# A change to a kernel

A Trainium2 kernel in Tile. Each change is traced through the code before it is run; then its result is given, and at the end why.

## The inputs

From the reference program:

~~~python
D_MODEL = 1024
BATCH = 1
SEQ = 1024
DEPTH = 1
RW_HEADS = 8
RW_HEAD_DIM = 64
RW_DIM = RW_HEADS * RW_HEAD_DIM
RW_DECAY_LORA = 64
RW_A_LORA = 64
RW_GATE_LORA = 128
RW_SIZES = (RW_DIM, RW_DIM, RW_DIM, RW_DECAY_LORA, RW_A_LORA, RW_GATE_LORA)
RW_COLS = 3 * RW_DIM + RW_DECAY_LORA + RW_A_LORA + RW_GATE_LORA
RW_GN_EPS = 64e-5
DSA_HEADS = 8
DSA_LATENT = 128
DSA_Q_DIM = DSA_HEADS * DSA_LATENT
IDX_HEADS = 4
IDX_DIM = 64
TOPK_MAX = 256
Q_BLOCK = 128
REL_BUCKETS = 32
REL_MAX_DIST = 128
IN_SIZES = (RW_COLS, DSA_Q_DIM, DSA_LATENT, IDX_HEADS * IDX_DIM, IDX_DIM, IDX_HEADS, D_MODEL, D_MODEL)
IN_COLS = RW_COLS + DSA_Q_DIM + DSA_LATENT + IDX_HEADS * IDX_DIM + IDX_DIM + IDX_HEADS + 2 * D_MODEL
PEER_HEADS = 8
PEER_N_KEYS = 128
PEER_N_EXPERTS = PEER_N_KEYS * PEER_N_KEYS
PEER_KEY_DIM = 128
PEER_HALF = PEER_KEY_DIM // 2
PEER_TOPK = 16
PEER_CHUNK = 128
LN_EPS = 1e-5
DEEPNORM_ALPHA = (2.0 * DEPTH) ** 0.25
DEEPNORM_BETA = (8.0 * DEPTH) ** -0.25
~~~

The reference program's inputs, by name, type and shape:

~~~text
x: float32 [1, 1024, 1024]
c: float32 [1, 1024]
w_ada: float32 [1, 1024, 6144]
b_ada: float32 [1, 6144]
w_in: float32 [1, 1024, 5316]
rw_mu: float32 [1, 1792]
rw_w0: float32 [1, 512]
rw_w2: float32 [1, 64, 512]
rw_a0: float32 [1, 512]
rw_a2: float32 [1, 64, 512]
rw_g2: float32 [1, 128, 512]
rw_k_k: float32 [1, 512]
rw_k_a: float32 [1, 512]
rw_r_k: float32 [1, 8, 64]
rw_gn_g: float32 [1, 512]
rw_gn_b: float32 [1, 512]
dsa_kv_g: float32 [1, 128]
idx_k_g: float32 [1, 64]
idx_k_b: float32 [1, 64]
rel_bias: float32 [32, 8]
w_br_a: float32 [1, 512, 1024]
w_br_b: float32 [1, 1024, 1024]
w_out: float32 [1, 1024, 1024]
ln1_g: float32 [1, 1024]
ln1_b: float32 [1, 1024]
peer_wq: float32 [1, 1024, 1024]
peer_keys: float32 [1, 8, 2, 128, 64]
peer_u: float32 [1, 16384, 1024]
peer_v: float32 [1, 16384, 1024]
ln2_g: float32 [1, 1024]
ln2_b: float32 [1, 1024]
~~~

## The kernel

This version passes the check below. Parts that the changes do not touch are left out, as marked.

~~~python
import math
from contextlib import ExitStack, nullcontext
import numpy as np
import concourse.bass as bass
import concourse.tile as tile
from concourse import mybir
F32 = mybir.dt.float32
F32R = mybir.dt.float32r
BF = mybir.dt.bfloat16
I32 = mybir.dt.int32
U32 = mybir.dt.uint32
AF = mybir.ActivationFunctionType
OP = mybir.AluOpType
AX = mybir.AxisListType
PSUM = bass.MemoryType.PSUM
# ... lines 16 to 20 left out
GB = 3
RB = 2
WB = 3
EXTRA = 10
ALB = 2
AB = 12
LAG = 4
EARLY = 128
M1 = 3
J0 = 4
JF = 0
TAIL = 0
REUSE = "tile"
ONV = (2, 7)
MODV = 6
MIDDLE = 300
MWB = 3
PA = 2
SQ = 6
# ... lines 40 to 46 stand in the diff
NG = 3
TD = NG * 128
DN = 1024 - TD
CUT = 384
PAIRS = 3
BIG = 1.0e30
NEG = -3.0e38
# ... lines 54 to 58 left out
_COLS = {}
def _t5_bucket(n):
    n = np.maximum(n, 0)
    nf = np.maximum(n, 1).astype(np.float32)
    large = 16 + (np.log(nf / np.float32(16)) / np.float32(math.log(128 / 16)) * np.float32(16)).astype(np.int32)
    return np.where(n < 16, n, np.minimum(large, 31))
def _consts():
    parts, at = [], 0
    def add(name, m):
        nonlocal at
        m = np.asarray(m, np.float32)
        full = np.zeros((128, m.shape[1]), np.float32)
        full[: m.shape[0]] = m
        parts.append(full)
        _COLS[name] = (at, m.shape[1])
        at += m.shape[1]
    r = np.arange(128)
# ... lines 76 to 81 left out
    add("smask", np.where(t < 64, (s % 64) < (t % 64), (s % 64) <= (t % 64)))
    t64 = np.arange(64)[None, :]
# ... lines 84 to 86 left out
        add(f"lev{l}", (s6 // (2 * m) == t64 // (2 * m)) & (s6 % (2 * m) < m) & (t64 % (2 * m) >= m))
    add("id64", s % 64 == t64)
    add("blk", same)
    add("cen", np.eye(128) - same / 64.0)
    exp = np.zeros((8, 4, 128))
    for p in range(4):
# ... lines 93 to 104 stand in the diff
    more[:, 1024:1152] = np.eye(128)
    more[:, 1152:1280] = t
# ... lines 107 to 112 stand in the diff
PC = {}
def _pc():
    at = 0
    for name, n in (("mu", 14), ("a0", 4), ("kk", 4), ("ka", 4), ("rk", 4), ("gng", 4), ("gnb", 4),
                    ("cT", 8), ("bada", 48), ("ln1g", 8), ("ln1b", 8)):
        PC[name] = (at, n)
        at += n
    return at
NPC = _pc()
RW = {"kvg": (0, 128), "ikg": (128, 64), "ikb": (192, 64),
      "ln1g": (256, 1024), "ln1b": (1280, 1024), "ln2g": (2304, 1024), "ln2b": (3328, 1024),
      "bada": (4352, 6144), "gng": (10496, 512)}
def layout(i):
    f = lambda n: np.asarray(i[n], dtype=np.float32)
    cc = np.ascontiguousarray
# ... lines 128 to 137 left out
    def coltiles(m):
        return cc(np.stack([ktile(m[:, j:j + 128]) for j in range(0, m.shape[1], 128)]))
# ... lines 140 to 143 left out
    out["wz"] = np.concatenate([coltiles(m) for m in (rw, q, ga, gb)])
    out["wkvx"] = ktile(np.concatenate([kv, ki, wi, np.zeros((1024, 60), np.float32), qi], 1))
# ... lines 146 to 152 left out
    out["pc"] = cc(np.concatenate(cols, 1))
    out["rows"] = cc(np.concatenate([f("dsa_kv_g")[0], f("idx_k_g")[0], f("idx_k_b")[0],
# ... lines 155 to 175 left out
def body(tc, a, out, dbg=None, ntiles=8, mark=lambda s: None):
# ... lines 177 to 181 left out
    gp = pool("gp", 1)
# ... lines 183 to 185 left out
    stg = p1.enter_context(tc.tile_pool(reuse_waits=REUSE, name="stg", bufs=2))
    cst = p1.enter_context(tc.tile_pool(reuse_waits=REUSE, name="cst", bufs=1))
    def pacc():
        return banks[0].tile([128, 512], F32, name="acc", bufs=2)
# ... lines 190 to 195 left out
    mm = nc.tensor.matmul
    V, A, G = nc.vector, nc.scalar, nc.gpsimd
    copy = lambda o, i, **k: A.activation(o, i, AF.Copy, **k)
    pc = cst.tile([128, NPC], F32, name="pc")
    nc.sync.dma_start(pc, a["pc"])
    def col(name, j=0, n=1):
        at, _ = PC[name]
# ... lines 203 to 218 left out
    def mod_slice(k, t, sd):
        pm = prw()
        parts = 9 - MODV
        acc = sd.tile([128, parts, 256], F32, name="macc", bufs=2)
# ... lines 223 to 234 left out
    def mod_rest(mp):
# ... lines 236 to 241 left out
        for g in range(4):
            accs[g] = mp.tile([128, 1024], F32, name="macc", bufs=2)
            for n in range(2):
                part = accs[g][:, n * 512:n * 512 + 512]
                for k in range(0, 8, 2):
                    wt = mp.tile([128, 2, 512], F32, name="mw", bufs=MWB)
                    at = (2 + g) * 1024 + n * 512
# ... lines 249 to 254 left out
                yield
# ... lines 256 to 260 left out
        yield
# ... lines 262 to 268 left out
        nc.tensor.transpose(pm[0:24, 0:128], modc[:, 24:48], ident)
        nc.tensor.transpose(pm[0:16, 128:256], aln, ident)
        rows = mp.tile([128, 256], F32, name="mrows")
        copy(rows[0:24, 0:128], pm[0:24, 0:128])
        copy(rows[0:16, 128:256], pm[0:16, 128:256])
        nc.sync.dma_start(modD[0:24], rows[0:24, 0:128])
        nc.sync.dma_start(modD[24:40], rows[0:16, 128:256])
        yield
    modD = tc.dram_tile([40, 128], F32, name="modD")
    def mod_row(dst, n):
        src = modD[8 * n:8 * n + 8, :].rearrange("a b -> (a b)")[None, :]
        nc.sync.dma_start(dst, src.to_broadcast([128, 1024]))
    C = cst.tile([128, NC_COLS], F32, name="C")
    def con(name, lo=0, hi=None, part=slice(0, 128)):
        at, n = _COLS[name]
        return C[part, at + lo: at + (n if hi is None else hi)]
    def rowb(dst, name, parts=128):
        at, n = RW[name]
        nc.sync.dma_start(dst, a["rows"][0:1, at:at + n].to_broadcast([parts, n]))
    ident, iota = (base.tile([128, 128], F32, name=n) for n in ("ident", "iota"))
    ranks = base.tile([128, 3, 16], BF, name="ranks")
    eps_ln = base.tile([128, 1], F32, name="eps_ln")
    omu = cst.tile([128, 14], F32, name="omu")
    ha0, oka = (cst.tile([128, 4], F32, name=n) for n in ("ha0", "oka"))
    aln = cst.tile([128, 16], F32, name="aln")
    pre_b = cst.tile([128, 640], BF, name="pre_b")
# ... lines 295 to 300 stand in the diff
        nc.sync.dma_start(ident, a["more"][:, 1024:1152])
        nc.sync.dma_start(C, a["consts"])
        V.memset(eps_ln, LN_EPS)
        V.memset(eps_gn, GN_EPS)
        V.tensor_copy(ident_b, ident)
        V.tensor_scalar(omu, col("mu", 0, 14), -1.0, 1.0, op0=OP.mult, op1=OP.add)
# ... lines 307 to 309 left out
        nc.sync.dma_start(ind8.rearrange("p a b -> p (a b)"), a["more"][:, 1328:1360])
        V.memset(pre_b, 1.0)
        pre = stg.tile([128, 512], F32, name="zs")
        nc.sync.dma_start(pre[:, 0:128], a["more"][:, 0:128])
        V.tensor_copy(pre_b[:, 0:128], pre[:, 0:128])
        nc.sync.dma_start(iota, a["more"][:, 1152:1280])
        rowb(gnx.rearrange("p a b -> p (a b)"), "gng", 8)
        V.tensor_tensor(gnx, gnx, spread(), op=OP.mult)
        more = stg.tile([128, 512], F32, name="zs")
# ... lines 319 to 327 stand in the diff
        pb = ptp()
# ... lines 329 to 341 stand in the diff
    wix = cst.tile([128, 8, 4], F32, name="wix")
    carry = cst.tile([128, 14], F32, name="carry")
    V.memset(carry, 0.0)
    ST = cst.tile([128, 4, 64], F32, name="ST")
    V.memset(ST, 0.0)
    def split_w(src, n):
        parts = []
        for c in range(0, n, 512):
            raw = wts.tile([128, 512], F32, name="wraw")
            nc.sync.dma_start(raw, src[:, c:c + 512])
            hi = wts.tile([128, 512], F32R, name="whi", bufs=3)
            lo = wts.tile([128, 512], F32R, name="wlo", bufs=3)
            copy(hi, raw)
            G.tensor_tensor(lo, raw, hi.bitcast(F32), op=OP.subtract)
# ... lines 356 to 367 left out
    gaD, gbD, qD, qiD, yaD, ybD, mbD, sgD, rwD, bvD, glD = ({} for _ in range(11))
    for H in range(2):
        rwD[H] = tc.dram_tile([4 // NP, 5, NP, 128, 512], F32, name=f"rwD{H}")
        bvD[H] = tc.dram_tile([4, 128, 512], F32, name=f"bvD{H}")
        glD[H] = tc.dram_tile([128, 512], F32, name=f"glD{H}")
        sgD[H] = tc.dram_tile([4, 128, 512], F32, name=f"sgD{H}")
        qD[H] = tc.dram_tile([8, 128, 512], F32, name=f"qD{H}")
        qiD[H] = tc.dram_tile([2, 2, 128, 512], F32R, name=f"qiD{H}")
        gaD[H] = tc.dram_tile([8, 128, 512], F32, name=f"gaD{H}")
        gbD[H] = tc.dram_tile([8, 128, 512], F32, name=f"gbD{H}")
        mbD[H] = tc.dram_tile([8, 128, 512], F32, name=f"mbD{H}")
        yaD[H] = tc.dram_tile([4, 128, 512], F32, name=f"yaD{H}")
        ybD[H] = tc.dram_tile([8, 128, 512], F32, name=f"ybD{H}")
    xaD = [tc.dram_tile([128, 1024], F32, name=f"xaD{i}") for i in range(NG)]
    h2D = [tc.dram_tile([128, 1024], F32, name=f"h2D{i}") for i in range(NG)]
    xaT = tc.dram_tile([128, 8, DN], F32, name="xaT")
    def split_act(hi, lo, src):
        ins = copy(hi, src)
        return ins, V.tensor_tensor(lo, src, hi.bitcast(F32), op=OP.subtract)
    def tanh_half(dst, src, bias=0.0):
        A.activation(dst, src, AF.Tanh, scale=0.5, bias=bias)
        G.tensor_scalar(dst, dst, 0.5, 0.5, op0=OP.mult, op1=OP.add)
    def h_slice(H, k, hi, lo, xt=None):
# ... lines 391 to 394 left out
    def kv_index(H, act_of, zp, after=lambda: None):
# ... lines 396 to 426 left out
        A.activation(sm, sm, AF.Sqrt, bias=eps_ln)
# ... lines 428 to 446 left out
    def zphase1(H, hh, zp, side, pace):
# ... lines 448 to 476 left out
        for p in range(4):
            pl = pacc()
# ... lines 479 to 490 left out
            pl = pacc()
# ... lines 492 to 525 left out
    def zphase2(H, act, js, side=iter(())):
        for j in js:
# ... lines 528 to 531 left out
            if j < 22:
                A.activation(zs, pt, AF.Copy, scale=-(128 ** -0.5))
                dst = qD[H][j - 14]
            else:
                A.activation(zs, pt, AF.Tanh, scale=0.5)
                dst = (gaD if j < 30 else gbD)[H][(j - 22) % 8]
            nc.sync.dma_start(dst, zs)
    anchors = [[], [], []]
    def rwkv(i, hf, rp, yp, ys):
        H, tt = divmod(i, 4)
# ... lines 542 to 565 left out
        pr = rp.tile([128, U, 3, 64], F32, name="pr")
# ... lines 567 to 584 left out
        at, x, m, qq = bb, r, kp, kk
# ... lines 586 to 591 left out
        V.tensor_tensor(w, at, lev(0), op=OP.mult)
# ... lines 593 to 620 left out
        bt = ed[:, 0:2 * W].rearrange("p (e a b) -> p e a b", e=2, a=U)
# ... lines 622 to 674 left out
    def staggered(gens, lag):
        live, n = [], 0
        while gens or live:
            if gens and n % lag == 0:
                live.append(gens.pop(0))
            live = [g for g in live if next(g, live) is not live]
            n += 1
    def rwkv_out(i, y, rp):
        H, tt = divmod(i, 4)
# ... lines 684 to 700 left out
        r2 = rp.tile([128, 768], F32, name="pr")[0:8, 0:128]
# ... lines 702 to 704 left out
        px, pg = prw(), prw()
# ... lines 706 to 709 left out
        V.tensor_tensor(yf, yf, px, op=OP.mult)
        G.tensor_tensor(yf, yf, bv, op=OP.add)
        V.tensor_tensor(yf, yf, pg, op=OP.mult)
# ... lines 713 to 715 left out
    def indexer(tiles, masks, work):
        nt = len(tiles)
        sco = {}
        for i in tiles:
# ... lines 720 to 723 left out
            for j in range(2):
                qi = work("qi").rearrange("p (n e b) -> p n e b", n=2, e=2)
                src = qiD[H][j, :, :, tt * 128:tt * 128 + 128].rearrange("n (e p) b -> p (n e) b", e=2)
# ... lines 727 to 742 left out
            V.tensor_tensor(s_[:, i * 128:n], s_[:, i * 128:n], con("caus_neg"), op=OP.add)
# ... lines 744 to 794 left out
        yield
        for u, i in enumerate(tiles):
# ... lines 797 to 801 left out
            for k0 in range(0, i + 1, 4):
                kn = min(4, i + 1 - k0)
                tp = ptp(BF)
                for k in range(kn):
                    nc.tensor.transpose(tp[:, k * 128:(k + 1) * 128], eq[:, (k0 + k) * 128:(k0 + k + 1) * 128], ident_b)
                copy(et[:, k0:k0 + kn, :].rearrange("p a b -> p (a b)"), tp[:, 0:kn * 128])
            se = work("se")
            for c0 in range(0, n, 512):
                wd = min(512, n - c0)
                pp = ptp()
                last = (c0 + wd) // 128 - 1
                for k in range(last + 1):
                    lo = max(0, k * 128 - c0)
                    r0 = 0 if k * 128 >= c0 else 128
                    mm(pp[:, lo:wd], lhsT=et[:, k, :], rhs=pre_b[:, r0:r0 + wd - lo], start=k == 0, stop=k == last)
                V.scalar_tensor_tensor(se[:, c0:c0 + wd], pp[:, :wd], need[:, u:u + 1], eq[:, c0:c0 + wd],
                                       op0=OP.is_le, op1=OP.mult)
            V.scalar_tensor_tensor(s_[:, :n], s_[:, :n], tf[:, u:u + 1], se[:, :n], op0=OP.is_le, op1=OP.subtract)
            copy(s_[:, :n], s_[:, :n], scale=BIG)
            yield i
    def attn(i, h, ap, mask):
# ... lines 823 to 829 stand in the diff
        pt = ap.tile([128, 512 * (H + 1)], F32, name="p", bufs=3)
        first = 3.0e38
        for c0 in range(0, n, 512):
            wd = min(512, n - c0)
            pl = ptp()
            bt = [k for k in (i - 1, i) if k >= 0 and c0 <= k * 128 < c0 + wd]
# ... lines 836 to 842 stand in the diff
                                   op1=OP.min, scale=1.0, scalar=first, accum_out=sm[:, j:j + 1])
            first = sm[:, j:j + 1]
        A.activation(pt[:, :n], pt[:, :n], AF.Exp, scale=-1.0, bias=first, accum_out=sm[:, 2:3])
        V.reciprocal(sm[:, 3:4], sm[:, 2:3])
        copy(pt[:, :n], pt[:, :n], scale=sm[:, 3:4])
        yield
        pTs = []
        for k0 in range(0, i + 1, 4):
            kn = min(4, i + 1 - k0)
            tp = ptp()
            for k in range(kn):
                nc.tensor.transpose(tp[:, k * 128:(k + 1) * 128], pt[:, (k0 + k) * 128:(k0 + k + 1) * 128], ident)
            pT = ap.tile([128, 512], F32, name="pT", bufs=2)
            copy(pT[:, :kn * 128], tp[:, :kn * 128])
            pTs.append(pT)
        py = pacc()
# ... lines 859 to 862 left out
        copy(yb, py[:, 0:128])
        nc.sync.dma_start(ybD[H][h, :, tt * 128:tt * 128 + 128], yb)
    def load_split(dst, src, n):
        for k in range(n):
            st = stg.tile([128, 512], F32, name="xt")
            nc.sync.dma_start(st, src[k])
            split_act(dst[:, 0, k, :], dst[:, 1, k, :], st)
    def merge_b(H, bz, rest):
        yb = bz.tile([128, 2, 8, 512], F32R, name="big")
        load_split(yb, ybD[H], 8)
        for d in range(8):
# ... lines 874 to 880 left out
            next(rest, None)
        for _ in rest:
            pass
    def merge(H, y, bz, mp, side, ties):
# ... lines 885 to 893 left out
        for d in range(8):
# ... lines 895 to 899 left out
            gt = stg.tile([128, 512], F32, name="zs")
            nc.sync.dma_start(gt, gaD[H][d])
            V.scalar_tensor_tensor(gt, gt, 1.0, pt, op0=OP.add, op1=OP.mult)
            ins = V.tensor_tensor(gt, gt, mb, op=OP.add)
            if H:
                anchors[2].append(ins)
# ... lines 906 to 912 stand in the diff
            w = split_w(a["wout"][d], 1024)
            pt = pacc()
            proj(pt, w, (mg[:, 0], mg[:, 1]), 8)
            xt = stg.tile([128, 512], F32, name="xt")
            nc.sync.dma_start(xt, a["xT"][:, d, t0:t0 + 512])
            copy(xt, xt, scale=ALPHA)
            if d == SQ:
                A.activation(mp.tile([128, 1], F32, name="sqrt"), eps_ln, AF.Sqrt)
# ... lines 921 to 927 stand in the diff
        if H == 0:
            for _ in side:
                pass
            for j, n in enumerate((3, 4, 1, 0)):
                mod_row(rows[j], n)
        for _ in ties:
            pass
        xns = []
        for tt in range(4):
            pl = [pacc(), pacc()] if tt == PA else [prw(), prw()]
            for d in range(8):
                nc.tensor.transpose(pl[d // 4][:, d % 4 * 128:(d % 4 + 1) * 128], vt[:, d, tt * 128:tt * 128 + 128], ident)
            xn = mp.tile([128, 1024], F32, name="xn", bufs=4)
            xns.append(xn)
            layernorm(xn, pl, mp)
            for n in range(2):
                pl = ptp()
                for d in range(4):
                    nc.tensor.transpose(pl[:, d * 128:(d + 1) * 128], xn[:, (4 * n + d) * 128:(4 * n + d + 1) * 128], ident)
                copy(hl[:, 4 * n:4 * n + 4, tt * 128:tt * 128 + 128], pl.rearrange("p (a b) -> p a b", a=4))
        c0 = min(512, max(0, TD - t0))
        dst = slice(t0 + c0 - TD, t0 + 512 - TD)
        for d in range(8):
# ... lines 951 to 954 left out
            split_act(h2T[:, 0, d, :], h2T[:, 1, d, :], h2)
        if c0 < 512:
            for n in range(2):
                G.dma_start(h2TD[:, n, :, dst], h2T[:, n, :, c0:])
        for tt, xn in enumerate(xns[:max(0, NG - 4 * H)]):
            i = H * 4 + tt
            for n, to in enumerate((xaD[i], h2D[i])):
                o = mp.tile([128, 1024], F32, name="xo", bufs=XOB)
                V.tensor_tensor(o, xn, rows[2 * n], op=OP.mult)
                G.tensor_tensor(o, o, rows[2 * n + 1], op=OP.add)
                nc.sync.dma_start(to, o)
        for h in range(8):
            w = split_w(a["wq"][h], 1024)
            pt = pacc()
            proj(pt, w, (h2T[:, 0], h2T[:, 1]), 8)
# ... lines 970 to 975 stand in the diff
            nc.sync.dma_start(xaT[:, d, dst], xa[:, c0:])
    def layernorm(dst, src, mp):
        st = mp.tile([128, 16], F32, name="lnst", bufs=2)
        for n in range(2):
            V.bn_stats(st[:, 6 * n:6 * n + 6], src[n])
        V.bn_aggr(st[:, 12:14], st[:, 0:12])
        A.activation(st[:, 14:15], st[:, 13:14], AF.Sqrt, bias=eps_ln)
        V.reciprocal(st[:, 14:15], st[:, 14:15])
        V.scalar_tensor_tensor(st[:, 15:16], st[:, 12:13], -1.0, st[:, 14:15], op0=OP.mult, op1=OP.mult)
        for n in range(2):
            A.activation(dst[:, n * 512:(n + 1) * 512], src[n], AF.Identity, scale=st[:, 14:15], bias=st[:, 15:16])
    def retrieve(i, keysT, tp_, then):
        v16 = tp_.tile([128, 16, 16], F32, name="v16")
        i16 = tp_.tile([128, 16, 16], U32, name="i16")
        for h2_ in range(4):
            qT = tp_.tile([128, 2, 128], F32, name="qT", bufs=2)
# ... lines 992 to 997 left out
            sc = tp_.tile([128, 4, 128], F32, name="sc", bufs=2)
            for e in range(2):
                copy(sc[:, e:4:2, :], pts[e][:, 0:2, :])
            if "s" in dbg:
                nc.sync.dma_start(dbg["s"][i * 128:(i + 1) * 128, 4 * h2_:4 * h2_ + 4, :], sc)
            s2 = tp_.tile([128, 4, 128], F32, name="s2")
# ... lines 1004 to 1006 left out
            for g, j in js:
                V.match_replace(out=s2[:, g, :], in_to_replace=v16[:, j, 0:8], in_values=sc[:, g, :], imm_value=NEG)
# ... lines 1009 to 1014 left out
            yield
        cand = tp_.tile([128, 8, NCAND], F32, name="cand")
        at = 0
        for a0 in range(8):
            nb = ROWS_B[a0]
            V.tensor_tensor(cand[:, :, at:at + nb], v16[:, 1:16:2, 0:nb],
                            v16[:, 0:16:2, a0:a0 + 1].to_broadcast([128, 8, nb]), op=OP.add)
            at += nb
        V.tensor_tensor(cand[:, :, at:at + 8], v16[:, 0:16:2, 8:16], v16[:, 1:16:2, 0:1].to_broadcast([128, 8, 8]),
                        op=OP.add)
        fb = tp_.tile([128, 16, 16], BF, name="fb")
        V.tensor_copy(fb, i16)
        df = tp_.tile([128, 16, 16], BF, name="df")
        V.tensor_copy(df[:, :, 0:1], fb[:, :, 0:1])
        V.tensor_tensor(df[:, :, 1:16], fb[:, :, 1:16], fb[:, :, 0:15], op=OP.subtract)
        tv = tp_.tile([128, 8, 16], F32, name="tv")
        pos = tp_.tile([128, 8, 16], U32, name="pos16")
        s2 = tp_.tile([128, 8, NCAND], F32, name="s2c")
        for h in range(8):
            V.max(out=tv[:, h, 0:8], in_=cand[:, h, :])
        for h in range(8):
            V.match_replace(out=s2[:, h, :], in_to_replace=tv[:, h, 0:8], in_values=cand[:, h, :], imm_value=NEG)
# ... lines 1037 to 1042 left out
        yield
        posb = tp_.tile([128, 128], BF, name="posb")
        V.tensor_copy(posb, pos.rearrange("p a b -> p (a b)"))
        wide = lambda name: tp_.tile([128, 64, 16], BF, name=name)
        def ranks_up_to(src, n):
            x = wide("wx")
            copy(x, src[:, :, None].to_broadcast([128, 64, 16]))
            ge = wide("ge")
            V.tensor_tensor(ge, x, ranks[:, n:n + 1, :].to_broadcast([128, 64, 16]), op=OP.is_ge)
            return ge
        def weighted(ge, wt, dst):
# ... lines 1054 to 1067 stand in the diff
            ge = ranks_up_to(posb[:, sl], 0)
            weighted(ge, first, i1[:, sl])
            weighted(ge, ranks[:, 1:2, None, :].to_broadcast([128, 4, 16, 16]), start[:, sl])
            V.tensor_tensor(posb[:, sl], posb[:, sl], start[:, sl], op=OP.subtract)
            weighted(ranks_up_to(posb[:, sl], 2), second, i2[:, sl])
        gates = tp_.tile([128, 128], F32, name="gates")
        gv = gates.rearrange("p (a b) -> p a b", a=8)
        V.tensor_tensor(gv, tv, tv[:, :, 0:1].to_broadcast([128, 8, 16]), op=OP.subtract)
        A.activation(gates, gates, AF.Exp)
        gs = tp_.tile([128, 8], F32, name="gs")
        V.tensor_reduce(gs, gv, axis=AX.X, op=OP.add)
        V.reciprocal(gs, gs)
        V.tensor_tensor(gv, gv, gs[:, :, None].to_broadcast([128, 8, 16]), op=OP.mult)
        if i < NG:
            ef = i1
            V.scalar_tensor_tensor(ef, i1, 128.0, i2, op0=OP.mult, op1=OP.add)
            idx = tp_.tile([128, 128], U32, name="idx")
# ... lines 1085 to 1090 left out
        then(i, (i1, i2, gates))
        yield
    def by_slot(found, dst):
        i1, i2, gates = found
        tp = ptp()
        for n, src in enumerate((i2, gates, i1)):
            nc.tensor.transpose(tp[:, n * 128:(n + 1) * 128], src, ident)
        copy(dst[:, 0:2, :].rearrange("p a b -> p (a b)"), tp[:, 0:256])
        copy(first_keys(dst), tp[:, 256:384])
    first_keys = lambda slots: slots[:, 2, 0:64].bitcast(BF)
    def gate_table(i, slots, sl, du, st, keys8):
        k1 = first_keys(slots)
        for b in range(16):
            s_ = st[:, b // 4 % 2]
            room = du.tile([128, 20, 128], F32, name="gt", bufs=2)
            oh2, oh1 = room[:, 0:8], room[:, 8:16]
            hot = room[:, 16:20].rearrange("p a b -> p (a b)").bitcast(BF).rearrange("p (a b) -> p a b", b=8)
            V.tensor_tensor(hot, keys8, k1[:, None, b * 8:b * 8 + 8].to_broadcast([128, 128, 8]), op=OP.is_equal)
            V.tensor_tensor(oh2, iota[:, None, :].to_broadcast([128, 8, 128]),
# ... lines 1110 to 1127 left out
        G.tensor_tensor(lo, raw, hi.bitcast(F32), op=OP.subtract)
        return hi, lo
    def mm3(pt, wh, wl, ah, al, k, last):
        mm(pt, lhsT=wh, rhs=ah, start=k == 0, stop=False)
        mm(pt, lhsT=wh, rhs=al, start=False, stop=False)
        mm(pt, lhsT=wl, rhs=ah, start=False, stop=last)
    HALVES = [slice(0, DN // 2), slice(DN // 2, DN)]
    def mm6(pts, wh, wl, ah, al, k, last, halves=HALVES):
# ... lines 1136 to 1139 left out
        for n, h in enumerate(halves):
            mm(pts[n], lhsT=wl, rhs=ah[:, h], start=False, stop=last)
    def dots_u(i1, du, h2T, bufs):
        uh, ul = split2(du, a["ut"][i1])
        pt = ppair(bufs)[:, :, 0:DN // 2]
        pts = [pt[:, n, :] for n in range(2)]
        for k in range(8):
            ks = slice(k * 128, k * 128 + 128)
            mm6(pts, uh[:, ks], ul[:, ks], h2T[:, 0, k, :], h2T[:, 1, k, :], k, k == 7)
        return pt
    by_half = lambda t: t.rearrange("p (h b) -> p h b", h=2)
    def dense_u(i1, du, dv, h2T, act, gt):
        t = dv.tile([128, 2, DN], F32R, name="A", bufs=AB)
        hi, lo = t[:, 0, :], t[:, 1, :]
        if i1 in ahead:
            al = dv.tile([128, DN], F32, name="al", bufs=ALB)
            nc.sync.dma_start(al, dotD[ahead[i1]])
            pt = ppair(PAIRS)[:, :, 0:DN // 2]
            A.activation(pt, by_half(al), AF.Gelu)
        else:
            pt = dots_u(i1, du, h2T, PAIRS)
            A.activation(pt, pt, AF.Gelu)
        pt4 = pt.rearrange("p h (a b) -> p h a b", b=32)
        V.tensor_tensor(pt4, pt4, gt[:, :, i1 % 4, :].rearrange("p (h a) b -> p h a b", h=2), op=OP.mult)
        copy(by_half(hi), pt)
        V.tensor_tensor(by_half(lo), pt, by_half(hi.bitcast(F32)), op=OP.subtract)
        act[i1] = (hi, lo)
    def dense_v(g, d, du, act, yacc, halves=HALVES):
        vh, vl = split2(du, a["vt"][g, d])
# ... lines 1169 to 1174 left out
        src, dst = pts[0], yacc[:, d, halves[0]]
        if len(halves) == 2:
            src, dst = pt[:, :, 0:DN // 2], by_half(yacc[:, d, :])
        V.scalar_tensor_tensor(dst, src, modc[:, 40 + d:41 + d], dst, op0=OP.mult, op1=OP.add)
    def grow(bufs=GB):
        return gp.tile([128, 1024], F32, name="g", bufs=bufs)
    def behind(row):
        for (lo, hi), at in zip(((ROW0, ROW1), (ROW1, EARLY)), anchors[1:]):
# ... lines 1183 to 1193 stand in the diff
        h2 = gp.tile([128, 1024], F32, name="gh2")
        nc.sync.dma_start(h2, h2D[i])
        if i > 0:
            hp = pg.tile([128, 1024], F32, name="pg")
            copy(hp, h2)
            h2 = hp
        dots = gp.tile([128, 128], F32, name="dots")
        for n in range(4):
            half = slice(64 * (n % 2), 64 * (n % 2) + 64)
            if n == 2:
                acc = pg.tile([128, 1024], F32, name="pg")
            for k in range(half.start, half.stop):
# ... lines 1206 to 1212 stand in the diff
                    if n < 2:
                        V.scalar_tensor_tensor(u, u, 1.0, h2, op0=OP.mult, op1=OP.mult, accum_out=dots[:, k:k + 1])
                    elif k == 0:
# ... lines 1216 to 1221 stand in the diff
        return acc
    def out_rows(r0, n, v, dst, g, b, st, spread=False):
        p = slice(0, n)
        for h in range(2):
            V.bn_stats(st[p, 6 * h:6 * h + 6], v[h][p])
        V.bn_aggr(st[p, 12:14], st[p, 0:12])
        A.activation(st[p, 14:15], st[p, 13:14], AF.Sqrt, bias=eps_ln[p])
        V.reciprocal(st[p, 14:15], st[p, 14:15])
        if spread:
            V.scalar_tensor_tensor(st[p, 15:16], st[p, 12:13], -1.0, st[p, 14:15], op0=OP.mult, op1=OP.mult)
            for h in range(2):
                hs = slice(512 * h, 512 * h + 512)
                A.activation(dst[p, hs], v[h][p], AF.Identity, scale=st[p, 14:15], bias=st[p, 15:16])
                V.tensor_tensor(dst[p, hs], dst[p, hs], g[p, hs], op=OP.mult)
                G.tensor_tensor(dst[p, hs], dst[p, hs], b[p, hs], op=OP.add)
        else:
            V.tensor_scalar(st[p, 15:16], st[p, 12:13], -1.0, None, op0=OP.mult)
            for h in range(2):
                hs = slice(512 * h, 512 * h + 512)
# ... lines 1241 to 1255 stand in the diff
        out_rows(i * 128, 128, (y2[:, 0:512], y2[:, 512:1024]), y2, g, b, gp.tile([128, 16], F32, name="lnst"), last)
    def fin_rows(du):
        ln, dst = (du.tile([128, 2, 1024], F32, name="gt", bufs=2) for _ in range(2))
        rowb(ln[:, 0], "ln2g")
        rowb(ln[:, 1], "ln2b")
        return ln[:, 0], ln[:, 1], dst
    def fin1(c0, c1, rows, dv, yacc):
        mark("fin1")
        for c in range(c0, c1, 128):
# ... lines 1265 to 1267 left out
            for d in range(8):
                nc.tensor.transpose(v[d // 4][0:n, d % 4 * 128:(d % 4 + 1) * 128], yacc[:, d, c:c + n], ident)
            out_rows(TD + c, n, v, rows[2][:, c // 128 % 2], *rows[0:2],
                     dv.tile([128, 16], F32, name="lnst", bufs=2), True)
    def retrieve_all(tiles, tk, then=lambda i, found: None):
        keysT = tk.tile([128, 8, 128], F32, name="keysT")
        nc.sync.dma_start(keysT, a["keysT"].rearrange("p (h n) -> p h n", h=8))
        for i in tiles:
            yield from retrieve(i, keysT, tk, then)
    slots = {}
    def by_slots(i, f):
        if i >= NG:
            slots[i] = tk.tile([128, 3, 128], F32, name="slots", bufs=2)
            by_slot(f, slots[i])
    qTD = [tc.dram_tile([128, 8, 512], F32, name=f"qTD{i}") for i in range(2)]
    h2TD = tc.dram_tile([128, 2, 8, DN], F32R, name="h2TD")
    gtD = tc.dram_tile([DN // 32, 128, 128, 32], F32, name="gtD")
    ahead = [i1 for i1 in range(128) if i1 % 8 < (J0 + (i1 // 8 % 16 < EXTRA) if i1 >= 8 else JF)]
    ahead = {i1: n for n, i1 in enumerate(ahead)}
    dotD = tc.dram_tile([len(ahead), 128, DN], F32, name="dotD")
    maskD = [tc.dram_tile([128, 1024], BF, name=f"maskD{i}") for i in range(4)]
    idxD = [tc.dram_tile([128, 128], U32, name=f"idxD{i}") for i in range(8)]
    gateD = [tc.dram_tile([128, 128], F32, name=f"gateD{i}") for i in range(8)]
    def tie_steps(index1, masks1):
        for i in index1:
            m1 = stg.tile([128, 512], F32, name="zs").bitcast(BF)[:, 0:128 * (i + 1)]
            copy(m1, masks1[i][:, 0:128 * (i + 1)])
            nc.sync.dma_start(maskD[i - 4][:, 0:128 * (i + 1)], m1)
            yield
    for H in range(2):
# ... lines 1298 to 1300 left out
        with tc.tile_pool(reuse_waits=REUSE, name=f"at{H}", bufs=1) as ap:
            masks = {i: ap.tile([128, 128 * (i + 1)], BF if H else F32, name=f"mask{i % 4}") for i in tiles}
            hh = big.tile([128, 2, 8, 512], F32R, name="big")
            act = (hh[:, 0], hh[:, 1])
            def work0(name):
                if name in ("scr", "scr2", "eq", "se"):
                    return ap.tile([128, 1024], BF, name="p", bufs=3)
                if name == "et":
                    return ap.tile([128, 1024], BF, name="pT", bufs=2)
# ... lines 1310 to 1313 left out
                return ap.tile([128, 256], F32, name="bias", bufs=2)
            with tc.tile_pool(reuse_waits=REUSE, name=f"zp{H}", bufs=1) as zp, tc.tile_pool(reuse_waits=REUSE, name=f"sd{H}", bufs=1) as sd:
                mark(f"z1_{H}")
                if H == 0:
                    def slice0(k):
                        mod_slice(k, mod_load(k, sd), sd)
                        h_slice(0, k, hh[:, 0, k, :], hh[:, 1, k, :])
                        return hh[:, 0, k, :], hh[:, 1, k, :]
# ... lines 1322 to 1328 stand in the diff
                    next(index0)
                    side = iter(())
                else:
                    for i in tiles:
                        nc.sync.dma_start(masks[i], maskD[i - 4][:, 0:128 * (i + 1)])
                    side = retrieve_all(range(1), sd)
                    for _ in range(6):
                        next(side, None)
                    for k in range(8):
                        h_slice(1, k, hh[:, 0, k, :], hh[:, 1, k, :])
# ... lines 1339 to 1345 stand in the diff
                        xt = sd.tile([128, 8, 256], F32, name="wada", bufs=3)[:, 0:2].rearrange("p a b -> p (a b)")
                        h_slice(1, k, hl_[:, 0], hl_[:, 1], xt)
                        return hl_[:, 0], hl_[:, 1]
                    kv_index(1, slice1, zp, norm)
                    acc1 = gp.tile([128, 1024], F32, name="gacc")
                    masks1 = {i: acc1 if i == 4 else grow() for i in range(4, 8)}
                    w1 = gp.tile([128, 2048], BF, name="gh2")
                    sm1 = gp.tile([128, 128], F32, name="dots")
                    flip1 = iter(range(99))
                    def work1(name):
                        if name == "rl":
                            n = next(flip1) % 2 * 1024
# ... lines 1358 to 1360 left out
                        if name == "se":
                            return stg.tile([128, 512], F32, name="zs").bitcast(BF)
                        return sm1 if name == "sm" else w1[:, 0:1024] if name in ("scr", "eq") else w1[:, 1024:2048]
                    index1 = indexer(range(4, 8), masks1, work1)
                    next(index1)
                    for _ in index0:
                        pass
                else:
                    norm()
                mark(f"z2a_{H}")
                zphase2(H, act, range(14, 22), side)
                for _ in side:
                    pass
            with tc.tile_pool(reuse_waits=REUSE, name=f"rw{H}", bufs=RWB) as rp, \
                    tc.tile_pool(reuse_waits=REUSE, name=f"md{H}", bufs=1) as md:
                mark(f"rwkv{H}")
                ys = {}
                staggered([rwkv(i, hf, rp, big, ys) for i in tiles for hf in range(4 // NP)], LAG)
                mark(f"attn{H}")
                heads = [attn(i, h, ap, masks[i]) for i in tiles for h in range(8)]
                for n in range(34):
                    for g in heads[n:n + 1] + heads[max(0, n - 2):max(0, n - 1)]:
                        next(g, None)
# ... lines 1384 to 1386 left out
                if H == 0:
                    mark("idx1")
                    next(index1)
                mark(f"merge{H}")
                merge_b(H, big, iter(()))
                if H == 0:
                    mark("idx1")
                    ties = tie_steps(index1, masks1)
                    for _ in range(TIES):
                        next(ties)
# ... lines 1397 to 1399 left out
        if H == 1:
            tkp = tc.tile_pool(reuse_waits=REUSE, name="tk", bufs=1, side="right")
            tk = tkp.__enter__()
        with tc.tile_pool(reuse_waits=REUSE, name=f"mg{H}", bufs=1) as mp:
            if H == 0:
                side = mod_rest(mp)
            else:
                side = retrieve_all(range(1, M1), tk, by_slots)
            mark(f"merge{H}")
            merge(H, ys[4 * H + 3], big, mp, side, ties if H == 0 else iter(()))
            for _ in side:
                pass
        bz.close()
    p1.close()
    if dbg and ntiles == 0:
        es.close()
        return
# ... lines 1417 to 1424 stand in the diff
                tc.tile_pool(reuse_waits=REUSE, name="ps2", bufs=2, space=PSUM) as banks[0]:
            st = sl.tile([128, 2, 128, 32], F32, name="st")
            keys8 = sl.tile([128, 128, 8], BF, name="keys8")
            copy(keys8, iota[:, :, None].to_broadcast([128, 128, 8]))
            found = {}
            def table(i, f=None):
                if f:
                    by_slots(i, f)
                found[i] = gate_table(i, slots[i], sl, du, st, keys8)
# ... lines 1434 to 1453 stand in the diff
                tc.tile_pool(reuse_waits=REUSE, name="ps3", bufs=PAIRS, space=PSUM) as banks[0]:
            yacc = dv.tile([128, 8, DN], F32, name="yacc")
            gts = {}
            def gate_rows(i1):
                gts[i1 // 4] = du.tile([128, DN // 32, 4, 32], F32, name="gt", bufs=2)
                nc.sync.dma_start(gts[i1 // 4], gtD[:, :, i1 // 4 * 4:i1 // 4 * 4 + 4, :].rearrange("a p b c -> p a b c"))
            for g in range(16):
                first = range(g * 8, g * 8 + 8)
                if g == 0:
                    first = sorted(first, key=lambda i1: (i1 in ahead, i1))
                for j, i1 in enumerate(first):
                    if i1 // 4 not in gts:
                        gate_rows(i1)
                    dense_u(i1, du, dv, h2T, act, gts[i1 // 4])
                    if g == 0 and j == 3:
                        nc.sync.dma_start(yacc, xaT)
                    if g > 0 and j < 4:
                        dense_v(g - 1, 2 * j, du, act, yacc)
                        dense_v(g - 1, 2 * j + 1, du, act, yacc)
            ln = fin_rows(du)
            for c0, c1 in ((0, CUT), (CUT, DN)):
                for d in range(8):
# ... lines 1476 to 1483 stand in the diff
    import concourse.bacc as _bacc
    from concourse.bass_utils import run_bass_kernel_spmd as _run
    nc = _bacc.Bacc("TRN2", target_bir_lowering=False, num_devices=1)
    arrays, args = {}, {}
    for name, arr in layout(inputs).items():
        arr = np.ascontiguousarray(arr)
# ... lines 1490 to 1497 left out
~~~

## The check

Each version is built for the chip and then run in the instruction-level simulator with its race detector on. The run must end, and the outputs must be finite and agree with the reference within bounds. A version can fail by a data race, a semaphore race, a deadlock, NaN or inf, wrong values, a read of memory that it has not written, or a refusal by the build. The simulator fills memory that was never written with NaN and refuses most reads of bytes that still belong to an earlier tile. Tile gives a tile its slot at its first write; tiles of one tag take their slots in the order in which the code first writes them, while other ready work may be reordered; a deadlock over slots is found when the kernel is built.

## Change 1, to the kernel above

~~~diff
--- before.py
+++ after.py
@@ -40,7 +40,7 @@
 XOB = 2
 QIB = 2
 GM = 1
-QS = 1
+GX = 3
 TIES = 3
 ROW0 = 8
 ROW1 = 128
@@ -93,12 +93,11 @@
         for i in range(128):
             exp[2 * p + i // 64, p, i] = 1
     add("caus_neg", np.where(t <= s, 0.0, NEG))
-    add("caus_big", np.where(t <= s, 0.0, BIG))
     x = np.arange(384)
     b = _t5_bucket(255 - x)
     oh = (np.arange(32)[:, None] == b[None, :]) * 1.0
     oh[31] -= 1.0
-    more = np.zeros((128, 128 + 384 + 512 + 256 + 48 + 32), np.float32)
+    more = np.zeros((128, 128 + 384 + 512 + 256 + 48 + 32 + 128), np.float32)
     more[:, :128] = s <= t
     more[:32, 128:512] = -oh
     more[:8, 512:1024] = exp.reshape(8, 512)
@@ -107,6 +106,7 @@
     st = np.concatenate([[0], np.cumsum(ROWS_B)[:-1]])
     more[:, 1280:1328] = np.concatenate([st, np.diff(st, prepend=0), np.arange(16)])[None]
     more[:, 1328:1360] = exp.transpose(2, 1, 0).reshape(128, 32)
+    more[:, 1360:1488] = np.eye(128)[::-1]
     return np.concatenate(parts, 1), more
 CONSTS, MORE = _consts()
 NC_COLS = CONSTS.shape[1]
@@ -295,6 +295,7 @@
     ind8 = cst.tile([128, 4, 8], F32, name="ind8")
     gnx = cst.tile([8, 4, 128], F32, name="gnx")
     g2 = cst.tile([128, 512], F32, name="g2")
+    back = cst.tile([128, 128], F32, name="back")
     ident_b = cst.tile([128, 128], BF, name="ident_b")
     eps_gn = cst.tile([128, 1], F32, name="eps_gn")
     def constants():
@@ -319,9 +320,9 @@
         nc.sync.dma_start(more[:, 128:176], a["more"][:, 1280:1328])
         V.tensor_copy(ranks.rearrange("p a b -> p (a b)"), more[:, 128:176])
         nc.sync.dma_start(g2, a["lora"][:, 1024:1536])
-    biasT = tc.dram_tile([4, 128, 2, 256], F32, name="biasT")
-    def bias_tiles(tile_):
-        biasd = tc.dram_tile([8, 128, 384], F32, name="biasd")
+        nc.sync.dma_start(back, a["more"][:, 1360:1488])
+    biasV = tc.dram_tile([8, 384], F32, name="biasV")
+    def bias_rows(tile_):
         oh = tile_()
         nc.sync.dma_start(oh[0:32, 384:392], a["relb"])
         nc.sync.dma_start(oh[0:32, 0:384], a["more"][0:32, 128:512])
@@ -329,13 +330,7 @@
         mm(pb[0:8, 0:384], lhsT=oh[0:32, 384:392], rhs=oh[0:32, 0:384], start=True, stop=True)
         bvec = tile_()
         copy(bvec[0:8, 0:384], pb[0:8, 0:384])
-        nc.sync.dma_start(biasd, bvec[0:8, None, 0:384].to_broadcast([8, 128, 384]))
-        for h in range(8):
-            src = bass.AP(tensor=biasd.tensor, offset=biasd.offset + h * 128 * 384 + 127,
-                          ap=[[383, 128], [1, 256]])
-            bt = tile_()
-            nc.sync.dma_start(bt[:, 0:256], src)
-            nc.sync.dma_start(biasT[h // 2, :, h % 2, :], bt[:, 0:256])
+        nc.sync.dma_start(biasV, bvec[0:8, 0:384])
     ckv = cst.tile([128, 8, 128], F32, name="ckv")
     ckvT = cst.tile([128, T], F32, name="ckvT")
     kidT = cst.tile([128, T], F32R, name="kidT")
@@ -823,7 +818,7 @@
         H, tt = divmod(i, 4)
         n = (i + 1) * 128
         bias = ap.tile([128, 256], F32, name="bias", bufs=2)
-        nc.sync.dma_start(bias, biasT[h // 2, :, h % 2, :])
+        nc.sync.dma_start(bias, bass.AP(tensor=biasV.tensor, offset=biasV.offset + h * 384, ap=[[1, 128], [1, 256]]))
         q = ap.tile([128, 128], F32, name="q", bufs=2)
         nc.sync.dma_start(q, qD[H][h, :, tt * 128:tt * 128 + 128])
         sm = ap.tile([128, 4], F32, name="asm", bufs=4)
@@ -836,7 +831,7 @@
             mm(pl[:, :wd], lhsT=q, rhs=ckvT[:, c0:c0 + wd], start=True, stop=not bt)
             for k in bt:
                 o = 0 if k == i - 1 else 128
-                mm(pl[:, k * 128 - c0:(k + 1) * 128 - c0], lhsT=ident, rhs=bias[:, o:o + 128], start=False,
+                mm(pl[:, k * 128 - c0:(k + 1) * 128 - c0], lhsT=back, rhs=bias[:, o:o + 128], start=False,
                    stop=k == bt[-1])
             j = c0 // 512
             V.tensor_tensor_reduce(out=pt[:, c0:c0 + wd], in0=pl[:, :wd], in1=mask[:, c0:c0 + wd], op0=OP.add,
@@ -906,7 +901,7 @@
             split_act(mg[:, 0, d, :], mg[:, 1, d, :], gt)
             if "merged" in dbg:
                 nc.sync.dma_start(dbg["merged"][d * 128:(d + 1) * 128, t0:t0 + 512], gt)
-            if H or d % QS == QS - 1:
+            if H == 0 or d % 2:
                 next(side, None)
         vt = mp.tile([128, 8, 512], F32, name="vt")
         for d in range(8):
@@ -921,7 +916,8 @@
             ins = V.scalar_tensor_tensor(vt[:, d, :], pt, modc[:, 16 + d:17 + d], xt, op0=OP.mult, op1=OP.add)
             if H:
                 anchors[2].append(ins)
-            next(side, None)
+            if H == 0 or d % 2:
+                next(side, None)
         h2T = big("Q")
         hl = bz.tile([128, 16, 512], F32, name="big")
         rows = [hl[:, 8 + 2 * j:10 + 2 * j, :].rearrange("p a b -> p (a b)") for j in range(4)]
@@ -970,6 +966,8 @@
             qt = stg.tile([128, 512], F32, name="zs")
             copy(qt, pt)
             nc.sync.dma_start(qTD[H][:, h, :], qt)
+            if H and h % 2 == 0:
+                next(side, None)
         for d in range(8 if c0 < 512 else 0):
             xa = stg.tile([128, 512], F32, name="xt")
             A.activation(xa[:, c0:], hl[:, d, c0:], AF.Identity, scale=aln[:, d:d + 1], bias=aln[:, 8 + d:9 + d])
@@ -1054,14 +1052,10 @@
             pr = wide("wp")
             V.tensor_tensor(pr.rearrange("p (a b) c -> p a b c", a=4), ge.rearrange("p (a b) c -> p a b c", a=4), wt,
                             op=OP.mult)
-            V.tensor_tensor(pr[:, :, 0:8], pr[:, :, 0:8], pr[:, :, 8:16], op=OP.add)
-            s4 = tp_.tile([128, 64, 8], F32, name="wx")
-            V.tensor_tensor(s4[:, :, 0:4], pr[:, :, 0:4], pr[:, :, 4:8], op=OP.add)
-            V.tensor_tensor(s4[:, :, 0:2], s4[:, :, 0:2], s4[:, :, 2:4], op=OP.add)
-            V.tensor_tensor(dst, s4[:, :, 0], s4[:, :, 1], op=OP.add)
+            V.tensor_reduce(dst, pr, axis=AX.X, op=OP.add)
         i1 = tp_.tile([128, 128], F32, name="i1")
         i2 = tp_.tile([128, 128], F32, name="i2")
-        start = tp_.tile([128, 128], BF, name="start")
+        start = tp_.tile([128, 128], F32, name="start")
         for u in range(2):
             sl = slice(64 * u, 64 * u + 64)
             first, second = (df[:, 8 * u + n:8 * u + 8:2, None, :].to_broadcast([128, 4, 16, 16]) for n in range(2))
@@ -1183,11 +1177,22 @@
             if lo <= row < hi:
                 return tc.issue_after(at[(row - lo) * len(at) // (hi - lo)].ins)
         return nullcontext()
-    def peer_gather(i, du, dv, pg):
-        def index(at):
-            t = (gp if at < EARLY else du if at < MIDDLE else dv).tile([128, 128], U32, name="gidx")
+    def gather_all(at):
+        for i in range(NG):
+            acc = yield from peer_gather(i, at)
+            finish(i, acc, at)
+    def peer_gather(i, at):
+        pg = at["pg"]
+        def index(row):
+            t = (gp if row < EARLY else at["du"] if row < MIDDLE else at["dv"]).tile([128, 128], U32, name="gidx")
             nc.sync.dma_start(t, idxD[i])
             return t
+        def room(row):
+            if EARLY <= row < MIDDLE and row % (GB + GX) >= GB:
+                return at["sl"].tile([128, 1024], F32, name="gx", bufs=GX)
+            if row >= MIDDLE and row % (GB + GM) >= GB:
+                return at["dv"].tile([128, 1024], F32, name="g2", bufs=GM)
+            return grow()
         idx = None
         gates = gp.tile([128, 128], F32, name="ggate")
         nc.sync.dma_start(gates, gateD[i])
@@ -1206,7 +1211,7 @@
                 row = 64 * (4 * i + n) + k - half.start
                 if idx is None or row in (EARLY, MIDDLE):
                     idx = index(row)
-                u = grow() if row < MIDDLE or row % (GB + GM) < GB else dv.tile([128, 1024], F32, name="g2", bufs=GM)
+                u = room(row)
                 G.indirect_dma_start(out=u, out_offset=None, in_=a["u" if n < 2 else "v"],
                                      in_offset=bass.IndirectOffsetOnAxis(ap=idx[:, k:k + 1], axis=0))
                 with behind(row):
@@ -1216,6 +1221,7 @@
                         V.tensor_scalar(acc, u, dots[:, 0:1], None, op0=OP.mult)
                     else:
                         V.scalar_tensor_tensor(acc, u, dots[:, k:k + 1], acc, op0=OP.mult, op1=OP.add)
+                yield
             if n < 2:
                 A.activation(dots[:, half], dots[:, half], AF.Gelu)
                 V.tensor_tensor(dots[:, half], dots[:, half], gates[:, half], op=OP.mult)
@@ -1241,15 +1247,15 @@
                 V.scalar_tensor_tensor(dst[p, hs], v[h][p], st[p, 15:16], g[p, hs], op0=OP.add, op1=OP.mult)
             V.scalar_tensor_tensor(dst[p], dst[p], st[p, 14:15], b[p], op0=OP.mult, op1=OP.add)
         nc.sync.dma_start(out[r0:r0 + n, :], dst[p])
-    def finish(i, acc, dv, rows):
+    def finish(i, acc, at):
         last = i == NG - 1
-        row, xa = ((dv.tile([128, 2 * DN], F32, name="A", bufs=AB)[:, 0:1024] if last else grow()) for _ in range(2))
+        row, xa = ((at["dv"].tile([128, 2 * DN], F32, name="A", bufs=AB)[:, 0:1024] if last else grow()) for _ in range(2))
         mod_row(row, 2)
         y2 = gp.tile([128, 1024], F32, name="gacc")
         V.tensor_tensor(y2, acc, row, op=OP.mult)
         nc.sync.dma_start(xa, xaD[i])
         V.tensor_tensor(y2, y2, xa, op=OP.add)
-        g, b = rows[0:2] if last else (grow(), grow())
+        g, b = at["ln"][0:2] if last else (grow(), grow())
         if not last:
             rowb(g, "ln2g")
             rowb(b, "ln2b")
@@ -1322,7 +1328,7 @@
                     kv_index(0, slice0, zp, constants)
                     V.memset(masks[1][:, 0:128], 0.0)
                     for i in range(2):
-                        V.tensor_copy(masks[i][:, i * 128:], con("caus_big"))
+                        V.tensor_scalar(masks[i][:, i * 128:], con("caus_neg"), BIG / NEG, None, op0=OP.mult)
                     mark("idx0")
                     index0 = indexer([2, 3], masks, work0)
                     next(index0)
@@ -1339,7 +1345,7 @@
                 mark(f"z1_{H}b")
                 norm = zphase1(H, hh, zp, side, 1)
                 if H == 0:
-                    bias_tiles(lambda: sd.tile([128, 3, 256], F32, name="macc", bufs=2).rearrange("p a b -> p (a b)")[:, 0:512])
+                    bias_rows(lambda: sd.tile([128, 3, 256], F32, name="macc", bufs=2).rearrange("p a b -> p (a b)")[:, 0:512])
                     mark("idx1")
                     def slice1(k):
                         hl_ = zp.tile([128, 2, 512], F32R, name="kp", bufs=2)
@@ -1417,8 +1423,8 @@
     with tc.tile_pool(reuse_waits=REUSE, name="du", bufs=1) as du, \
             tc.tile_pool(reuse_waits=REUSE, name="pg", bufs=1, space=PSUM) as pg:
         h2T = du.tile([128, 2, 8, DN], F32R, name="h2T")
-        for n in range(2):
-            G.dma_start(h2T[:, n], h2TD[:, n])
+        for k in range(8):
+            G.dma_start(h2T[:, :, k], h2TD[:, :, k])
         act = {}
         mark("retr1")
         with tc.tile_pool(reuse_waits=REUSE, name="slots", bufs=1) as sl, \
@@ -1434,20 +1440,41 @@
             for i in slots:
                 table(i)
             side = retrieve_all(range(M1, 8), tk, table)
-            live = True
-            while live:
-                live = next(side, side) is not side
+            more = {"du": du, "sl": sl, "pg": pg}
+            rows = gather_all(more)
+            for _ in range(EARLY):
+                next(rows)
+            def dots_ahead():
+                for i1 in ahead:
+                    ds = sl.tile([128, DN], F32, name="ds", bufs=4)
+                    copy(by_half(ds), dots_u(i1, du, h2T, 2))
+                    nc.sync.dma_start(dotD[ahead[i1]], ds)
+                    yield
+            ahead_ = dots_ahead()
+            def beside(tables, dots, n):
                 for g in list(found.values()):
-                    for _ in range(3):
+                    for _ in range(tables):
                         next(g, None)
+                for _ in range(dots):
+                    next(ahead_, None)
+                for _ in range(n):
+                    next(rows)
+            steps = 6 * (8 - M1)
+            n = (MIDDLE - EARLY) // (steps + 6)
+            for k in range(steps):
+                next(side)
+                beside(3, 2, n)
+            for _ in side:
+                pass
+            for k in range(8):
+                beside(2, 1, n if k < 6 else 0)
+            for _ in range(MIDDLE - EARLY - n * (steps + 6)):
+                next(rows)
             for g in found.values():
                 for _ in g:
                     pass
-            mark("dots")
-            for i1 in ahead:
-                ds = sl.tile([128, DN], F32, name="ds", bufs=4)
-                copy(by_half(ds), dots_u(i1, du, h2T, 2))
-                nc.sync.dma_start(dotD[ahead[i1]], ds)
+            for _ in ahead_:
+                pass
         tkp.__exit__(None, None, None)
         mark("dense")
         with tc.tile_pool(reuse_waits=REUSE, name="dv", bufs=1) as dv, \
@@ -1476,8 +1503,9 @@
                     dense_v(15, d, du, act, yacc, (slice(c0, c1),))
                 fin1(c0, c1, ln, dv, yacc)
             mark("gather")
-            for i in range(NG):
-                finish(i, peer_gather(i, du, dv, pg), dv, ln)
+            more.update(dv=dv, ln=ln)
+            for _ in rows:
+                pass
     mark("end")
     es.close()
 def kernel(**inputs):
~~~

### Trace

1. Hunks in order.
- `QS` goes, `GX = 3` comes.
- Constant `caus_big` goes; `more` gains 128 columns holding a reversed identity.
- `cst` gains `back` [128,128], loaded in `constants()`.
- `biasd`/`biasT` become `biasV` [8,384]; `attn` reads it with a hand-built pattern and multiplies by `back`.
- `merge` paces `side` differently for H=1, and the `wq` loop also advances it.
- `weighted` uses `tensor_reduce`; `start` becomes F32.
- `peer_gather` becomes a generator under `gather_all`; rows 128 to 299 also use tag `gx` in `sl`.
- `finish` takes `at`; the masks come from `caus_neg`; `h2T` loads per k; the retr1 phase interleaves tables, dots and rows; the final phase drains `rows`.

2. Constants. Width is 128+384+512+256+48+32+128 = 1488, and `more[:, 1360:1488]` is exactly 128 columns after `1328:1360`. `C` loses 512 bytes per partition and `back` adds 512, so `cst` is level. `QS` and `caus_big` have no remaining printed user; the omitted lines cannot be checked.

3. Is the bias the same number? The old pattern started at 127 with partition step 383 over rows of 384: partition p, column x gave bvec[127-p+x]. The new pattern gives bias[p,x] = biasV[h, p+x]. The matmul gives out[m,n] = sum over k of back[k,m]*bias[k,n] = bias[127-m,n] = biasV[h,127-m+n]. These are equal. For o=128, n runs over 128..255 in the same way.

4. Bounds and writer of `biasV`: the largest offset is 7*384+127+255 = 3070, below 3072, and every h stays in its own row. All 384 columns of 8 rows are written by `nc.sync.dma_start(biasV, bvec[0:8, 0:384])`, called in H=0 before any attention. It is a DRAM source with overlapping rows, and the Trainium skill's DMA page allows a source to repeat. The old code addressed a `dram_tile` through `.tensor` and `.offset` in the same form, and the dependency goes by that tensor. `back` is F32 in SBUF like `ident`, written in `constants()` under `kv_index(0, ...)`. Legal stationary operand.

5. Masks: caus_neg is 0 or -3e38. Times BIG/NEG = -3.33e-9 gives -0.0 or about 1e30. There is no overflow, and the sign of zero does not matter to an add. The t<=s orientation is shared by both constants. The output is F32 for H=0. Values hold.

6. `merge` pacing. For H=0, the old test with QS=1 was always true and the new one is too. For H=1: 4 + 4 + 4 = 12 steps; `retrieve` yields four times in the `h2_` loop, once after the candidates and once after `then`, so 6 per tile and 12 for tiles 1 and 2. `for _ in side: pass` drains any rest. Do the new steps in the `wq` loop read something not yet written? Tiles 1 and 2 belong to the first half, so their queries were stored in the H=0 merge; the loop writes `qTD[1]`. The exact query load is omitted. The `pt` and `qt` tiles are consumed before `next(side, None)`, so nothing is held against the generator.

7. `weighted`: pr is BF [128,64,16], reduced on X to [128,64]. Could the builder object to low-precision accumulation? The destinations are `i1`, `i2` and `start`, all F32 now. Terms are integers up to 127 in size, exact in bf16, and sums are exact in fp32. `posb` minus `start` writes small integers back to BF. Same result as the tree.

8. `h2T`: eight DMAs of [128,2,640] cover k=0..7 and both halves, the same bytes as before. F32R on both sides counts as a cast, and the DMAs are still issued from `G`, which allows one.

9. Generator counts. `steps` = 6*(8-3) = 30, and `retrieve_all(range(3,8))` yields 5*6 = 30, so the bare `next(side)` never raises StopIteration. n = 172//36 = 4. Rows: 128 first, 30*4 = 120, 6*4 = 24, remainder 172-144 = 28. Total 300, so the last row in this phase is 299. Row 300 first asks for `at["dv"]`, after `more.update(dv=dv, ln=ln)` on the very dict the generator holds. No KeyError.

10. First trip: row 0, idx None, `gp` gidx. Row 127 yields before the Gelu; the 129th next runs Gelu, takes `acc` from pg, and row 128 takes gidx from `du`. 128%6 = 2 gives `grow()`; 129%6 = 3 gives `gx`. Middle: row 256 ends tile 0, so `finish(0)` runs in retr1 with `last` false and touches neither dv nor ln. It takes four `g` tiles in three slots; `row` is read before `g, b` are written, so the slots turn. Then i=1, idx None gives gidx from `du`. Last: row 299 (299%6 = 5) uses `gx`, consumed before `sl` closes.

11. Are idxD, gateD, h2D and xaD ready at the moved reads? Tile 0 was retrieved beside H=1's zphase1, tiles 1 and 2 in H=1's merge; xaD and h2D for 0..2 were stored in H=0's merge (`NG - 4 * H` = 3); modD was filled by `mod_rest`. All precede in code.

12. PSUM pg has bufs=1: acc(0) is last read in `finish(0)`, then `hp` for i=1, then acc(1) after the last n<2 read. No other generator uses pg, so interleaving cannot hold it. Is the `yield` inside `with behind(row)`? It is at the `with` line's own indentation, so the context does not leak into tables or dots.

13. Do tables still turn their slots? Tile 3's table starts at step 6 and takes 3 advances in each of 6 steps before tile 4's table starts: 18 against 16 b iterations. That is the old pace. Tile 7's table gets 3 + 16 and is then drained. Dots: `ahead` has 9*5+6*4 = 69 entries; 68 are taken, then the drain. `dots_u` holds nothing over its yield.

14. Space with `gx` in retr1. gp: 12288 + 4096 + 4096 + 3*512 + 64 = 22080. du: h2T 40960, gt 20480, split tiles about 32768 (from RB and WB, lines omitted), gidx 512: 94720. sl: 32768 + 2048 + 10240 + 12288 = 57344. tk about 31650. base about 1.5 KB. Sum near 207300 against about 212800, about 5.5 KB free, hidden tags aside. The passing dense phase on the same estimates: 22080 + 94720 + A 61440 + al 5120 + yacc 20480 + g2 4096 + about 640 + 1.5 KB, near 210100, higher than this one. The new phase is not the peak; it fits by this estimate.

15. Weighing. No printed line gives a fault. The riskiest new access is the gather of tiles 0 and 1 inside retr1, with slots of `g`, `gx`, gidx and pg; it is closed by `yield` following each row's consumer and by the retrievals standing earlier in code. Residual risk lies in the space estimate and in slot scheduling. The forecast is a pass.

Verdict before the run: it passes the check (chance of passing: 82 in 100).

### Result

The version passed the check. It also gave the right result on a Trainium2 chip.

## Why change 1 passed

A near version was refused by the build:

~~~text
ValueError: Not accumulating in float32! This might be a precision bug. Fix or silence `with nc.allow_low_precision(reason=...):`
  line 1342, in body: next(side, None)
  line 1282, in retrieve_all: yield from retrieve(i, keysT, tk, then)
  line 1064, in retrieve: weighted(ge, ranks[:, 1:2, None, :].to_broadcast([128, 4, 16, 16]), start[:, sl])
  line 1055, in weighted: V.tensor_reduce(dst, pr, axis=AX.X, op=OP.add)
~~~

From that version to this one:

~~~diff
--- before.py
+++ after.py
@@ -1056,5 +1056,5 @@
         i1 = tp_.tile([128, 128], F32, name="i1")
         i2 = tp_.tile([128, 128], F32, name="i2")
-        start = tp_.tile([128, 128], BF, name="start")
+        start = tp_.tile([128, 128], F32, name="start")
         for u in range(2):
             sl = slice(64 * u, 64 * u + 64)
~~~

The easiest place to break was the new reduction in `weighted`: `V.tensor_reduce(dst, pr, axis=AX.X, op=OP.add)`. It has three destinations: `i1[:, sl]`, `start[:, sl]` and `i2[:, sl]`. The kept line is `start = tp_.tile([128, 128], F32, name="start")`; `i1` and `i2` were F32 already.

The near version differs only in that tile's dtype, BF. Its build stopped with `Not accumulating in float32!`, and the traceback names the `weighted` call whose destination is `start[:, sl]`. The `i1` call stands just before it, also reads the BF tile `pr`, and was not refused. So the output's dtype decides, not the input's. The rule comes from the message: a `tensor_reduce` with add must write float32 unless the check is silenced with `allow_low_precision`.

In the earlier kernel `start` was BF without refusal. There `weighted` was a chain of `V.tensor_tensor` adds with no `tensor_reduce`, likely why the check did not fire.

The Trainium skill's VectorE page gives FP32 internal compute, so a BF `start` would be rounded only on the write. Whether the near version gives right values on the chip is not run.

The trace in hindsight. The forecast was right. Step 7 decided it: it asked about low-precision accumulation and closed it with "all F32 now", which the near version's message confirms.

Two steps have slips. Step 10 says "row 256 ends tile 0"; tile 0 ends at row 255, and `finish(0)` runs on the `next` that goes on to issue row 256, tile 1's first. Step 11 says tile 0 was retrieved "beside H=1's zphase1"; `for _ in range(6): next(side, None)` uses all six yields before that call. Neither changes the order relied on.

Step 14 rests on left-out lines: 32768 for the split tiles and 31650 for `tk`. The build settles that space and slots suffice, not those figures. Step 6's query load was also left out.

To carry over. When a chain of elementwise adds becomes a `tensor_reduce` with add, check the dtype of every destination passed to the helper: here the builder refused the one BF output and accepted F32 outputs reduced from a BF input.
